# A change to a kernel

A Trainium2 kernel in Tile. Each change is traced through the code before it is run; then its result is given, and at the end why.

## The inputs

From the reference program:

~~~python
D_MODEL = 1024
BATCH = 1
SEQ = 2048
DEPTH = 1
GRID_W = 64
CTX_LEN = 256
N_MIXERS = 3
EPS = 1e-6
D_FF = -(-8 * D_MODEL // (3 * 256)) * 256
D_RNN = (4 * D_MODEL // 3) // 256 * 256
LRU_BLOCK_W = 128
LRU_BLOCKS = D_RNN // LRU_BLOCK_W
LRU_C = 8.0
CONV_W = 4
CONV_LEFT = 2
NA_HEAD_DIM = 64
NA_HEADS = D_MODEL // NA_HEAD_DIM
WIN_ROWS = 8
WIN_COLS = 16
HG_DK = 128
HG_HEADS = D_MODEL // HG_DK
HG_DV = D_MODEL // HG_HEADS
HG_CHUNK = 64
kernel_name = 'hybrid_rglru_natten_hgrn2_prefix_trunk'
_drawn_inputs = setup_inputs
def setup_inputs(seed: int = 0) -> dict:
    key = jax.random.key(seed)
    ks = iter(jax.random.split(key, 32))
    def nrm(shape, scale):
        return scale * jax.random.normal(next(ks), shape, jnp.float32)
    n_a, n_b, n_c = [len(range(kind, DEPTH, N_MIXERS)) for kind in range(N_MIXERS)]
    u = jax.random.uniform(next(ks), (n_a, 2, D_RNN), jnp.float32, 0.9, 0.999)
    s = u ** (1.0 / LRU_C)
    inp = {}
    inp['x'] = nrm((BATCH, SEQ, D_MODEL), 1.0)
    inp['c'] = nrm((BATCH, D_MODEL), 1.0)
    inp['ctx'] = nrm((BATCH, CTX_LEN, D_MODEL), 1.0)
    inp['c_ctx'] = nrm((D_MODEL,), 1.0)
    inp['mod_w'] = nrm((DEPTH, D_MODEL, 6 * D_MODEL), D_MODEL ** -0.5)
    inp['mod_b'] = nrm((DEPTH, 6 * D_MODEL), 0.02)
    inp['norm_mix_g'] = 1.0 + nrm((DEPTH, D_MODEL), 0.02)
    inp['norm_ffn_g'] = 1.0 + nrm((DEPTH, D_MODEL), 0.02)
    inp['ffn_w_gu'] = nrm((DEPTH, D_MODEL, 2 * D_FF), D_MODEL ** -0.5)
    inp['ffn_w_down'] = nrm((DEPTH, D_FF, D_MODEL), D_FF ** -0.5)
    inp['lru_w_in'] = nrm((n_a, D_MODEL, 2 * D_RNN), D_MODEL ** -0.5)
    inp['lru_conv_w'] = nrm((n_a, CONV_W, D_RNN), CONV_W ** -0.5)
    inp['lru_conv_b'] = nrm((n_a, D_RNN), 0.02)
    inp['lru_gate_w'] = nrm((n_a, 2, 2, LRU_BLOCKS, LRU_BLOCK_W, LRU_BLOCK_W), LRU_BLOCK_W ** -0.5)
    inp['lru_gate_b'] = nrm((n_a, 2, 2, D_RNN), 0.02)
    inp['lru_lambda'] = jnp.log(s) - jnp.log1p(-s)
    inp['lru_w_out'] = nrm((n_a, D_RNN, D_MODEL), D_RNN ** -0.5)
    inp['na_w_qkv'] = nrm((n_b, D_MODEL, 3 * D_MODEL), D_MODEL ** -0.5)
    inp['na_q_norm_g'] = 1.0 + nrm((n_b, NA_HEAD_DIM), 0.02)
    inp['na_k_norm_g'] = 1.0 + nrm((n_b, NA_HEAD_DIM), 0.02)
    inp['na_rpb'] = nrm((n_b, NA_HEADS, 2 * WIN_ROWS - 1, 2 * WIN_COLS - 1), 0.05)
    inp['na_w_o'] = nrm((n_b, D_MODEL, D_MODEL), D_MODEL ** -0.5)
    inp['hg_w_in'] = nrm((n_c, D_MODEL, 5 * D_MODEL), D_MODEL ** -0.5)
    inp['hg_lb_logits'] = nrm((DEPTH, D_MODEL), 0.1)
    inp['hg_norm_g'] = 1.0 + nrm((n_c, HG_DV), 0.02)
    inp['hg_w_o'] = nrm((n_c, D_MODEL, D_MODEL), D_MODEL ** -0.5)
    return inp
def setup_inputs(seed=0):
    import zlib
    import numpy as np
    out = dict(_drawn_inputs(seed))
    spreads = {}
    factors = {'ctx': 3.35, 'norm_mix_g': 3.055, 'norm_ffn_g': 8.0, 'lru_gate_b': 8.0}
    for name, (base, spread) in spreads.items():
        noise = np.random.default_rng([zlib.crc32(name.encode()), seed]).standard_normal(out[name].shape)
        drawn = base * np.exp(spread * noise) if base else spread * noise
        out[name] = __import__('jax').numpy.asarray(drawn.astype(out[name].dtype))
    for name, factor in factors.items():
        out[name] = (out[name] * factor).astype(out[name].dtype)
    return out
~~~

## The kernel

This version passes the check below. Parts that the changes do not touch are left out, as marked.

~~~python
import concourse.bass as bass
import concourse.tile as tile
from concourse import mybir
from concourse.masks import make_identity
F32 = mybir.dt.float32
F32R = mybir.dt.float32r
I32 = mybir.dt.int32
AF = mybir.ActivationFunctionType
ALU = mybir.AluOpType
PSUM = bass.MemoryType.PSUM
P = 128
D = 1024
KD = D // P
R = 1280
NB = R // P
FF = 2816
NF = FF // P
T = 2048
C = 512
NC_ = T // C
TC = 256
# ... lines 22 to 26 left out
    def tile(self, shape, dtype, *, tag, **kw):
        return self.pool[tag].tile(shape, dtype, tag=tag, **kw)
class Trunk:
    def __init__(self, tc, io):
        self.tc, self.nc, self.io = tc, tc.nc, io
# ... lines 32 to 40 left out
    def act(self, out, in_, func, bias=0.0, scale=1.0):
        return self.table(self.nc.scalar.activation(out, in_, func, bias=bias, scale=scale))
    def split_w(self, raw, name, eng_h=None, eng_l=None):
        nc = self.nc
        n = raw.shape[-1]
        pool, b = (self.wp, 3) if n == 1024 else (self.te, 2)
        h = pool.tile([P, n], F32R, tag=f"wh{n}", name=f"wh_{name}", bufs=b)
        l = pool.tile([P, n], F32R, tag=f"wl{n}", name=f"wl_{name}", bufs=b)
        if eng_h == "v":
            nc.vector.tensor_copy(h, raw)
        else:
            nc.scalar.copy(h, raw)
        (eng_l or nc.vector).tensor_tensor(out=l, in0=raw, in1=h.bitcast(F32), op=ALU.subtract)
# ... lines 54 to 60 stand in the diff
            return self.split_w(raw, name, **kw)
    def mm3(self, ps, w, x, first, last, shared=False):
        mm = self.nc.tensor.matmul
        mm(ps, w[0], x[0], start=first, stop=False, skip_group_check=shared)
        mm(ps, w[0], x[1], start=False, stop=False, skip_group_check=shared)
        mm(ps, w[1], x[0], start=False, stop=last, skip_group_check=shared)
    def bank(self, name, n=C):
        t = self.pp.tile([P, C], F32, tag="ps", name=name, bufs=7)
        return t[:, :n]
# ... lines 70 to 78 left out
        for _ in range(3):
# ... lines 80 to 84 left out
    def spread(self, y, name):
        nc = self.nc
        n = y.shape[-1]
        diag = self.sp.tile([P, n, P], F32, tag="diag", name=f"{name}_diag", bufs=1)
        nc.vector.tensor_tensor(
            out=diag, in0=self.ident.unsqueeze(1).broadcast_to((P, n, P)),
            in1=y.unsqueeze(2).broadcast_to((P, n, P)), op=ALU.mult)
# ... lines 92 to 97 stand in the diff
        make_identity(nc, self.ident)
        self.ones = cp.tile([P, P], F32, name="ones")
        nc.vector.memset(self.ones, 1.0)
        def load(key, shape):
            t = cp.tile(list(shape), F32, name=f"c_{key}")
            nc.sync.dma_start(t, io[key])
# ... lines 104 to 112 left out
    def constants_rest(self):
        nc, cp, io = self.nc, self.cp, self.io
        def load(key, shape):
            t = cp.tile(list(shape), F32, name=f"c_{key}")
            nc.sync.dma_start(t, io[key])
            return t
        self.conv_w = load("conv_w", (P, NB, 4))
        self.conv_b = load("conv_b", (P, NB))
        self.gate_b = load("gate_b", (P, 2, 2, NB))
        lam = load("lam", (P, 2 * NB))
        v = nc.vector
        t = lambda s: cp.tile([P, 2 * NB], F32, name=f"sp_{s}")
        m, e, z, z2, p = t("m"), t("e"), t("z"), t("z2"), t("p")
        v.tensor_scalar(out=m, in0=lam, scalar1=-1.0, scalar2=0.0, op0=ALU.mult, op1=ALU.max)
        v.tensor_scalar(out=e, in0=lam, scalar1=-1.0, scalar2=None, op0=ALU.mult)
        v.tensor_tensor(out=e, in0=e, in1=lam, op=ALU.min)
        self.act(e, e, AF.Exp)
        v.tensor_scalar_add(z2, e, 2.0)
        v.reciprocal(z2, z2)
        v.tensor_tensor(out=z, in0=e, in1=z2, op=ALU.mult)
        v.tensor_tensor(out=z2, in0=z, in1=z, op=ALU.mult)
        v.memset(p, 2.0 / 17)
        for k in range(15, 0, -2):
            v.tensor_tensor(out=p, in0=p, in1=z2, op=ALU.mult)
            v.tensor_scalar_add(p, p, 2.0 / k)
        v.tensor_tensor(out=p, in0=p, in1=z, op=ALU.mult)
        v.tensor_tensor(out=p, in0=p, in1=m, op=ALU.add)
        self.c_a = cp.tile([P, 2, NB], F32, name="c_a")
        self.c_t = cp.tile([P, 2, NB], F32, name="c_t")
        v.tensor_scalar_mul(self.c_a.rearrange("p d n -> p (d n)"), p, -LRU_C)
# ... lines 143 to 155 stand in the diff
        sel = self.cp.tile([P, 2], F32, name="sel")
        nc.vector.tensor_tensor(out=sel, in0=self.ident[:, 0:2], in1=self.ident[:, 2:4], op=ALU.add)
        self.mod_st, self.sel = st, sel
# ... lines 159 to 175 stand in the diff
        for i in range(4):
            nc.tensor.matmul(pc[:, i, :], rows[:, i * P : (i + 1) * P], sel,
                             start=(i == 0), stop=(i == 3), skip_group_check=True)
        kb, part = (q // 2) * 4, q % 2
        ks = slice(kb, kb + 4)
        wide = lambda t: t.unsqueeze(2).broadcast_to((P, 4, 2))
        if part == 0:
            nc.vector.tensor_tensor(out=self.B[:, ks, :], in0=pc, in1=wide(self.mod_b[:, ks]), op=ALU.add)
        else:
            nc.vector.tensor_tensor(out=self.A[:, ks, :], in0=pc, in1=wide(self.mb1[:, KD + kb : KD + kb + 4]),
                                    op=ALU.add)
            nc.vector.tensor_tensor(out=self.A[:, ks, :], in0=self.A[:, ks, :], in1=wide(self.g_mix[:, ks]),
                                    op=ALU.mult)
    def mod_rest(self, m):
# ... lines 190 to 196 stand in the diff
        for kk in range(1, KD):
            nc.vector.scalar_tensor_tensor(out=acc, in0=raw[:, kk, :], scalar=self.sc[:, kk, 0:1],
                                           in1=acc, op0=ALU.mult, op1=ALU.add)
        return lambda: self.mod_rest_sum(m, acc)
    def mod_rest_sum(self, m, acc):
        nc = self.nc
        ps = self.pp.tile([P, C], F32, tag="st", name=f"ps_modr{m}", bufs=1)[:, :1]
# ... lines 204 to 210 left out
    def norm1_stats(self, seg):
# ... lines 212 to 214 left out
        for j in range(n):
            t0 = seg * C + j * P
            xt = self.te.tile([P, D], F32, tag="xtok", name=f"xtok{seg}_{j}", bufs=1)
            nc.sync.dma_start(xt, self.io["x"][t0 : t0 + P])
            nc.scalar.activation(xt, xt, AF.Square, accum_out=ss[:, j : j + 1])
        return self.rstd_of(ss, f"rstd{seg}")
    def norm1_first(self, seg):
        nc = self.nc
# ... lines 223 to 237 stand in the diff
            if k:
                sq = self.tp.tile([P, C], F32, tag="g", name=f"sq{seg}_{k}", bufs=2)[:, :n]
            nc.scalar.activation(sq, xs[k], AF.Square)
            if k:
                (nc.vector if seg < 0 else nc.gpsimd).tensor_tensor(out=acc, in0=acc, in1=sq, op=ALU.add)
        return acc, xs
    def norm1_sums(self, seg, acc):
        nc = self.nc
        n = acc.shape[-1] // P
        ps = self.bank(f"ss_ps{seg}", n)
        for j in range(n):
            nc.tensor.matmul(ps[:, j : j + 1], acc[:, j * P : (j + 1) * P], self.ones[:, :1],
                             start=(j == 0), stop=(j == n - 1), skip_group_check=True)
        return self.rstd_of(ps, f"rstd{seg}")
    def norm1_apply(self, seg, bc, xs=None, ks=range(KD)):
        nc = self.nc
        s = 1 if seg < 0 else 0
        n = TC if seg < 0 else C
        out = []
        for k in ks:
            if xs is None:
                xr = self.te.tile([P, C], F32, tag="xr", name=f"xr{seg}_{k}", bufs=3)
                nc.sync.dma_start(xr, self.io["x_t"][seg][:, k, :])
            else:
                xr = xs[k]
# ... lines 263 to 275 stand in the diff
                l = self.hp.tile([P, C], F32R, tag="hx", name=f"hl{seg}_{k}", bufs=self.nh)
            b = self.B[:, k, s : s + 1]
            nc.scalar.activation(h, xr, AF.Identity, bias=b, scale=1.0)
            nc.vector.scalar_tensor_tensor(out=l, in0=xr, scalar=b, in1=h.bitcast(F32),
# ... lines 280 to 296 stand in the diff
        nc = self.nc
        L = TC if seg < 0 else C
        ps = self.bank(f"ps_rec{seg}_{n}", L)
        for k in range(KD):
            ws = slice(k * P, (k + 1) * P)
            self.mm3(ps, (w[0][:, ws], w[1][:, ws]), hx[k], k == 0, k == KD - 1)
        with self.tc.high_priority(offset=150):
            return self.conv(seg, n, ps, L)
    def conv(self, seg, n, ps, L):
        nc = self.nc
        X = self.tp.tile([P, C + 8], F32, tag="X", name=f"X{seg}_{n}", bufs=2)
# ... lines 308 to 319 left out
        u, uh, ul = self.u_tiles(seg, n, w_)
# ... lines 321 to 328 left out
        return dict(seg=seg, n=n, u=u, uh=uh, ul=ul, w=w_, start=start)
    def gate_unit(self, seg, n, w, hx, direct=False):
        nc = self.nc
        ps = self.bank(f"ps_gate{seg}_{n}")
        for k in range(KD):
            ws = slice(k * P, (k + 1) * P)
            self.mm3(ps, (w[0][:, ws], w[1][:, ws]), hx[k], k == 0, k == KD - 1)
        g = self.tp.tile([P, C], F32, tag="g", name=f"g{seg}_{n}", bufs=2)
        if direct:
            self.act(g, ps, AF.Gelu_apprx_tanh)
# ... lines 339 to 400 stand in the diff
                nc.sync.dma_start(self.d_rec[n], hb[:, 2:])
            else:
# ... lines 403 to 413 stand in the diff
        self.d_rec = [self.dp.tile([P, C], F32, name=f"d_rec{n}") for n in range(NB)]
        self.d_rg = [self.dp.tile([P, NB, C], F32, name=f"d_rg{c}") for c in range(NC_)]
        self.d_x1 = [self.dp.tile([P, KD, C], F32, name=f"d_x1{c}") for c in range(NC_)]
# ... lines 417 to 527 stand in the diff
        if t is None:
            t = self.te.tile([P, C], F32, tag="xr", name=f"rec_{n}", bufs=3)
            nc.sync.dma_start(t, self.d_rec[n])
        nc.vector.tensor_tensor(out=g, in0=t, in1=g, op=ALU.mult)
        nc.sync.dma_start(self.d_rg[NC_ - 1][:, n, :], g)
    def rg_parts(self, c, tags):
        nc = self.nc
        rg = []
        for n in range(NB):
            raw = self.temp(tags, "rgr", f"rgr{c}_{n}")
# ... lines 538 to 541 left out
                h, l = (self.hp.tile([P, C], F32R, tag="h2", name=f"rg{s}{c}_{n}", bufs=20) for s in "hl")
# ... lines 543 to 546 left out
    def x1_of(self, c, d, ps, ts, acc, tags):
        nc = self.nc
        n = ts.stop - ts.start
        x1 = self.temp(tags, "x1", f"x1_{c}_{d}_{ts.start}")[:, :n]
# ... lines 551 to 555 left out
    def square_sum(self, c, d, x1, acc, tags):
# ... lines 557 to 560 left out
        else:
            sq = self.temp(tags, "sq", f"sq{c}_{d}")[:, :n]
            nc.scalar.activation(sq, x1, AF.Square)
            nc.vector.tensor_tensor(out=acc, in0=acc, in1=sq, op=ALU.add)
    def bc_of(self, c, acc, name):
        nc = self.nc
        n = acc.shape[-1] // P
        ps = self.pp.tile([P, C], F32, tag="st", name=f"ss_ps{name}", bufs=1)[:, :n]
        for j in range(n):
            nc.tensor.matmul(ps[:, j : j + 1], acc[:, j * P : (j + 1) * P], self.ones[:, :1],
# ... lines 571 to 579 stand in the diff
            ps = [self.bank(f"ps_wo{c}_{dg}{i}") for i in range(4)]
            for np_ in range(NB // 2):
                w = self.unit(self.io["w_out"][dg, np_], f"wo{c}_{dg}{np_}")
                for i in range(4):
                    for j in range(2):
                        n = 2 * np_ + j
                        ws = slice(j * C + i * P, j * C + (i + 1) * P)
# ... lines 587 to 590 left out
    def w_out_halves(self, c, rg, tags, beside):
# ... lines 592 to 594 left out
        for t in range(2):
            ts = slice(t * H, (t + 1) * H)
            acc = both[:, ts]
            ps = [self.bank(f"ps_wo{c}_{t}{i}") for i in range(4)]
            for np_ in range(NB // 2):
                ws2 = [self.unit(self.io["w_out"][dg, np_], f"wo{c}_{t}{dg}{np_}") for dg in range(2)]
                for d in range(KD):
                    for j in range(2):
                        n = 2 * np_ + j
                        w = ws2[d // 4]
                        ws = slice(j * C + (d % 4) * P, j * C + (d % 4 + 1) * P)
# ... lines 606 to 609 left out
            for i in range(KD // 2):
                two = self.temp(tags, "x1", f"x1_{c}_{i}_{t}")[:, :].rearrange("p (d t) -> p d t", d=2)
                nc.sync.dma_start(two, self.io["x_t"][c][:, 2 * i : 2 * i + 2, ts])
                for e in range(2):
                    d, x1 = 2 * i + e, two[:, e, :]
# ... lines 615 to 620 left out
    def norm2(self, c, k, h, l, ts, bc):
        nc = self.nc
        n = ts.stop - ts.start
        x1 = self.tp.tile([P, C], F32, tag="x1", name=f"x1n_{c}_{k}_{ts.start}", bufs=self.nx)[:, :n]
# ... lines 625 to 632 left out
        return tuple(self.hp.tile([P, C], F32R, tag="h2", name=f"h2{s}{c}_{k}", bufs=20) for s in "hl")
    def up_mm(self, c, f, ab, ps, h2, t=None):
        w = self.unit(self.io["gu"][f, ab], f"gu{c}_{f}_{ab}_{t}")
        ts = slice(0, C) if t is None else slice(t * C // 2, (t + 1) * C // 2)
        for k in range(KD):
            ws = slice(k * P, (k + 1) * P)
# ... lines 639 to 642 left out
        s = self.tp.tile([P, C], F32, tag="silu", name=f"silu{c}_{f}", bufs=2)
# ... lines 644 to 650 left out
    def ffn_up(self, c, h2, after, second_half=None):
# ... lines 652 to 669 left out
    def ffn_down(self, c, a, after=None):
        nc, io = self.nc, self.io
        for dg in range(2):
            ps = [self.bank(f"ps_dn{c}_{dg}{i}") for i in range(4)]
            for fp in range(NF // 2):
                w = self.unit(io["down"][dg, fp], f"dn{c}_{dg}{fp}")
                for i in range(4):
                    for j in range(2):
                        f = 2 * fp + j
                        ws = slice(j * C + i * P, j * C + (i + 1) * P)
                        self.mm3(ps[i], (w[0][:, ws], w[1][:, ws]), a[f], f == 0, f == NF - 1)
                if after:
                    after(dg, fp)
            for i in range(4):
                d = 4 * dg + i
                x1 = self.tp.tile([P, C], F32, tag="x1", name=f"x1o_{c}_{d}", bufs=self.nx)
                nc.sync.dma_start(x1, self.d_x1[c][:, d, :])
                nc.vector.scalar_tensor_tensor(out=x1, in0=ps[i], scalar=self.modv[:, 24 + d : 25 + d], in1=x1,
                                               op0=ALU.mult, op1=ALU.add)
# ... lines 689 to 698 stand in the diff
        def beside_out(t, np_):
            if t == 1 and np_ == 1:
                half.append(self.bc_of(top, half[0], f"{top}_0"))
            if t == 1 and np_ >= 2:
                for k in range(3 * (np_ - 2), min(3 * (np_ - 1), KD)):
                    self.norm2(top, k, *h2[k], slice(0, H), half[1])
        for acc in self.w_out_halves(top, self.rg_parts(top, T2), T2, beside_out):
            half.append(acc)
        acc1 = half[-1]
        def second_half():
            bc1 = self.bc_of(top, acc1, f"{top}_1")
            for k in range(KD):
                self.norm2(top, k, *h2[k], slice(H, C), bc1)
        for c in range(top, -1, -1):
            def beside_up(f, c=c):
                for g in sums:
                    g()
# ... lines 716 to 729 stand in the diff
                    k = fp - 3
                    h2.append(self.h2_tiles(c - 1, k))
                    self.norm2(c - 1, k, *h2[k], slice(0, C), bc[0])
            self.ffn_down(c, a, beside_down)
    def run(self):
        tc = self.tc
        with (
            tc.tile_pool(name="cp", bufs=1) as self.cp,
            tc.tile_pool(name="sp", bufs=2) as self.sp,
            tc.tile_pool(name="dp", bufs=1, space=bass.MemoryType.DRAM) as self.dp,
            tc.tile_pool(name="pp", bufs=1, space=PSUM) as self.pp,
            tc.tile_pool(name="wp", bufs=3) as self.wp,
        ):
            with (
                tc.tile_pool(name="s1a", bufs=1) as pa,
                tc.tile_pool(name="s1b", bufs=1) as pb,
# ... lines 746 to 753 stand in the diff
                tc.tile_pool(name="t2", bufs=1, reuse_waits="tile") as self.tp,
                tc.tile_pool(name="act", bufs=1, reuse_waits="tile") as self.ap_,
                tc.tile_pool(name="h2", bufs=1, reuse_waits="tile") as self.hp,
            ):
                self.te = self.tp
                self.sweep2()
def kernel(**inputs):
# ... lines 761 to 770 left out
    def wrow(a):
        m = a.shape[0] // P
        return a.reshape(m // 2, 2, P, 2, C).transpose(3, 0, 2, 1, 4).reshape(2, m // 2, P, 2 * C)
    arrays = {
        "x": x,
        "ctx": v["ctx"][0],
# ... lines 777 to 783 stand in the diff
        "g_ffn": cols(v["norm_ffn_g"][0]),
        "w_gate": wcol(w_in[:, :R]),
        "w_rec": wcol(w_in[:, R:]),
        "gate_w": v["lru_gate_w"][0].transpose(2, 3, 0, 1, 4).reshape(NB, P, 4 * P),
        "conv_w": v["lru_conv_w"][0].reshape(4, NB, P).transpose(2, 1, 0),
# ... lines 789 to 797 left out
    io = {k: nc.dram_tensor(f"in_{k}", a.shape, F32, kind="ExternalInput").ap() for k, a in arrays.items()}
    io["out"] = nc.dram_tensor("out_t", (NC_, P, KD, C), F32, kind="ExternalOutput").ap()
# ... lines 800 to 804 left out
~~~

## The check

Each version is built for the chip and then run in the instruction-level simulator with its race detector on. The run must end, and the outputs must be finite and agree with the reference within bounds. A version can fail by a data race, a semaphore race, a deadlock, NaN or inf, wrong values, a read of memory that it has not written, or a refusal by the build. The simulator fills memory that was never written with NaN and refuses most reads of bytes that still belong to an earlier tile. Tile gives a tile its slot at its first write; tiles of one tag take their slots in the order in which the code first writes them, while other ready work may be reordered; a deadlock over slots is found when the kernel is built. The race detector takes semaphore waits and drains, with what follows from them, as order. Queue order serves between TensorE's matmuls and transposes, except in the row-tile case below; on another engine it does not order a compute instruction's write after an earlier compute instruction's read, whatever the distance. It also counts as data races, when nothing orders them, two engines on one PSUM bank and 32-partition quadrant, reads included; two matmuls from different row tiles of one tiling mode into one bank and quadrant; and two Pool instructions in which different Q7 cores both read or both write the same 16 partitions, the cores being counted from each operand's start partition. A wait on an engine's compute instruction covers its earlier compute instructions. Most reads of SBUF or PSUM bytes last written under another tensor's name are refused, padding included.

## Change 1, to the kernel above

~~~diff
--- before.py
+++ after.py
@@ -54,7 +54,7 @@
         return h, l
     def unit(self, src, name, **kw):
         n = src.shape[-1]
-        pool, b = (self.wp, 4) if n == 1024 else (self.te, 1)
+        pool, b = (self.wp, 3) if n == 1024 else (self.te, 1)
         with self.tc.high_priority(offset=self.w_off):
             raw = pool.tile([P, n], F32, tag=f"raw{n}", name=f"raw_{name}", bufs=b)
             self.nc.sync.dma_start(raw, src)
@@ -92,6 +92,11 @@
         ps = self.bank(f"{name}_bc", n * P)
         nc.tensor.matmul(ps, self.ones, diag.rearrange("p n t -> p (n t)"), start=True, stop=True)
         return ps
+    def bc_sbuf(self, ps, name):
+        n = ps.shape[-1]
+        bc = self.sp.tile([P, C], F32, tag="bc", name=f"bc{name}", bufs=2)[:, :n]
+        self.nc.scalar.copy(bc, ps)
+        return bc
     def constants(self):
         nc, cp, io = self.nc, self.cp, self.io
         self.ident = cp.tile([P, P], F32, name="ident")
@@ -143,13 +148,14 @@
         v.tensor_scalar_mul(self.c_t.rearrange("p d n -> p (d n)"), p, 0.5 * LRU_C)
         self.state = cp.tile([P, 2, NB], F32, name="state")
         self.halo = cp.tile([P, NB, 4], F32, name="halo")
+        self.edge = cp.tile([P, NB, 3, 2], F32, name="edge")
     def mod_first(self):
         nc = self.nc
         self.A = self.cp.tile([P, KD, 2], F32, name="A_mix")
         self.B = self.cp.tile([P, KD, 2], F32, name="B_mix")
-        z = self.tp.tile([P, KD, P], F32, tag="a", name="mod_z", bufs=self.ng)
+        z = self.wp.tile([P, KD, P], F32, tag="raw1024", name="mod_z", bufs=3)
         nc.gpsimd.memset(z, 0.0)
-        st = self.tp.tile([P, KD, P], F32R, tag="r", name="mod_st", bufs=self.ng)
+        st = self.te.tile([P, KD, P], F32R, tag="xtok", name="mod_st", bufs=1)
         nc.vector.tensor_copy(z[:, :, 0:2], self.sc)
         nc.vector.tensor_copy(st, z)
         nc.vector.tensor_tensor(out=st[:, :, 2:4], in0=self.sc, in1=st[:, :, 0:2].bitcast(F32), op=ALU.subtract)
@@ -159,17 +165,15 @@
     def mod_quarter(self, q):
         nc, st, sel = self.nc, self.mod_st, self.sel
         ps = self.bank(f"ps_mod{q}")
-        for kp in range(KD // 2):
-            u = q * 4 + kp
-            tag, pool, b = (("raw1024", self.wp, 4), ("i", self.tp, self.ng), ("a", self.tp, self.ng))[u % 3]
-            raw = pool.tile([P, 2 * C], F32, tag=tag, name=f"raw_modf{u}", bufs=b)
-            nc.sync.dma_start(raw, self.io["mod_f"][q, kp])
-            h, l = self.split_w(raw, f"modf{u}")
-            for j in range(2):
-                k = 2 * kp + j
-                for w in (h, l):
-                    nc.tensor.matmul(ps, st[:, k, :], w[:, j * C : (j + 1) * C],
-                                     start=(k == 0 and w is h), stop=(k == KD - 1 and w is l))
+        for k in range(KD):
+            raw = self.tp.tile([P, C], F32, tag="i", name=f"raw_modf{q}_{k}", bufs=self.ni)
+            nc.sync.dma_start(raw, self.io["mod_f"][q, k])
+            h = self.tp.tile([P, C], F32R, tag="a", name=f"wh_modf{q}_{k}", bufs=self.na)
+            l = self.tp.tile([P, C], F32R, tag="a", name=f"wl_modf{q}_{k}", bufs=self.na)
+            nc.scalar.copy(h, raw)
+            nc.vector.tensor_tensor(out=l, in0=raw, in1=h.bitcast(F32), op=ALU.subtract)
+            for w in (h, l):
+                nc.tensor.matmul(ps, st[:, k, :], w, start=(k == 0 and w is h), stop=(k == KD - 1 and w is l))
         rows = self.tp.tile([P, C], F32, tag="g", name=f"mod_rows{q}", bufs=2)
         nc.scalar.copy(rows, ps)
         pc = self.pp.tile([P, C], F32, tag="st", name=f"ps_modc{q}", bufs=1)[:, :8].rearrange("p (i s) -> p i s", s=2)
@@ -190,7 +194,7 @@
         nc = self.nc
         if m == 2 * KD:
             self.modv = self.cp.tile([P, 32], F32, name="modv")
-        raw = self.wp.tile([P, KD, P], F32, tag="raw1024", name=f"raw_mod{m}", bufs=4)
+        raw = self.wp.tile([P, KD, P], F32, tag="raw1024", name=f"raw_mod{m}", bufs=3)
         nc.sync.dma_start(raw, self.io["mod_w"][m])
         acc = self.te.tile([P, P], F32, tag="macc", name=f"macc{m}", bufs=2)
         nc.vector.tensor_scalar_mul(acc, raw[:, 0, :], self.sc[:, 0, 0:1])
@@ -223,15 +227,14 @@
         n = TC if seg < 0 else C
         src = self.io["ctx_t"] if seg < 0 else self.io["x_t"][seg]
         xs = []
-        for k in range(0, KD, 2):
+        w = C // n
+        for k in range(0, KD, w):
             if seg < 0:
-                t = self.te.tile([P, 2, n], F32, tag="u", name=f"xc{k}", bufs=self.nu)
-            elif k < 6:
-                t = self.tp.tile([P, 2, n], F32, tag="r", name=f"x0_{k}", bufs=self.ng)
+                t = self.te.tile([P, w, n], F32, tag="u", name=f"xc{k}", bufs=self.nu)
             else:
-                t = self.te.tile([P, 2, n], F32, tag="xtok", name=f"x0_{k}", bufs=1)
-            nc.sync.dma_start(t, src[:, k : k + 2, :])
-            xs += [t[:, 0, :], t[:, 1, :]]
+                t = self.tp.tile([P, w, n], F32, tag="r", name=f"x0_{k}", bufs=self.nr)
+            nc.sync.dma_start(t, src[:, k : k + w, :])
+            xs += [t[:, j, :] for j in range(w)]
         acc = self.tp.tile([P, C], F32, tag="X", name=f"acc{seg}", bufs=2)[:, :n]
         for k in range(KD):
             sq = acc
@@ -263,13 +266,7 @@
             nc.vector.scalar_tensor_tensor(out=xr, in0=xr, scalar=self.A[:, k, s : s + 1], in1=bc,
                                            op0=ALU.mult, op1=ALU.mult)
             if seg < 0:
-                if k >= 6:
-                    hl = self.te.tile([P, 2, TC], F32R, tag="xr", name=f"hc{k}", bufs=3)
-                elif k % 2 == 0:
-                    two = self.tp.tile([P, 2, 2, TC], F32R, tag="ria"[k // 2], name=f"hc{k}", bufs=self.ng)
-                    hl = two[:, 0]
-                else:
-                    hl = two[:, 1]
+                hl = self.hp.tile([P, 2, TC], F32R, tag="hx", name=f"hc{k}", bufs=self.nh)
                 h, l = hl[:, 0, :], hl[:, 1, :]
             else:
                 h = self.hp.tile([P, C], F32R, tag="hx", name=f"hh{seg}_{k}", bufs=self.nh)
@@ -280,17 +277,19 @@
                                            op0=ALU.add, op1=ALU.subtract)
             out.append((h, l))
         return out
-    def slot(self, tag, seg, n, w, dt=F32, dirs=None):
-        width = C + 2
-        shape = [P, width] if dirs is None else [P, 2, width]
-        pool, bufs = (self.te, self.nu) if dirs is None else (self.tp, self.ng)
+    def slot(self, tag, seg, n, w, dt=F32):
         if seg >= 0:
-            t = pool.tile(shape, dt, tag=tag, name=f"{tag}{seg}_{n}", bufs=bufs)
-            return t[:, :w] if dirs is None else t[:, :, :w]
-        shape = [P, 2, TC] if dirs is None else [P, 2, 2, TC]
+            return self.te.tile([P, C + 2], dt, tag=tag, name=f"{tag}{seg}_{n}", bufs=self.nu)[:, :w]
         if n % 2 == 0:
-            self.packed[tag] = pool.tile(shape, dt, tag=tag, name=f"{tag}c_{n}", bufs=bufs)
+            self.packed[tag] = self.te.tile([P, 2, TC], dt, tag=tag, name=f"{tag}c_{n}", bufs=self.nu)
         return self.packed[tag][:, n % 2]
+    def gate_slot(self, tag, seg, n, d, w):
+        bufs = dict(r=self.nr, i=self.ni, a=self.na)[tag]
+        if seg >= 0:
+            return self.tp.tile([P, C + 2], F32, tag=tag, name=f"{tag}{seg}_{n}_{d}", bufs=bufs)[:, :w]
+        if d == 0:
+            self.packed[tag] = self.tp.tile([P, 2, TC], F32, tag=tag, name=f"{tag}c_{n}", bufs=bufs)
+        return self.packed[tag][:, d]
     def u_tiles(self, seg, n, w):
         return (self.slot("u", seg, n, w), self.slot("uh", seg, n, w, F32R), self.slot("ul", seg, n, w, F32R))
     def rec_unit(self, seg, n, w, hx):
@@ -339,62 +338,62 @@
             return g
         nc.scalar.copy(g, ps)
         nc.sync.dma_start(self.d_g[n][:, seg * C : (seg + 1) * C], g)
-    def z_units(self, units):
-        gw = {}
+    def z_unit(self, U, gw):
+        nc = self.nc
+        seg, w, n = U["seg"], U["w"], U["n"]
+        U["dirs"] = (0,) if 0 <= seg < NC_ - 1 else (0, 1)
+        cuts = [(0, w)] if w <= C else [(0, w - TC), (w - TC, w)]
+        U["r"], U["i"] = [], []
+        for d in range(2):
+            r = self.gate_slot("r", seg, n, d, w)
+            i = self.gate_slot("i", seg, n, d, w)
+            U["r"].append(r)
+            U["i"].append(i)
+            for q, dst in ((1, i), (0, r)):
+                ws = slice((2 * d + q) * P, (2 * d + q + 1) * P)
+                wg = (gw[0][:, ws], gw[1][:, ws])
+                for a, b in cuts:
+                    ps = self.bank(f"ps_z{seg}_{n}_{d}{q}_{a}", b - a)
+                    self.mm3(ps, wg, (U["uh"][:, a:b], U["ul"][:, a:b]), True, True)
+                    self.act(dst[:, a:b], ps, AF.Sigmoid, bias=self.gate_b[:, d, q, n : n + 1])
+            nc.gpsimd.tensor_tensor(out=i, in0=i, in1=U["u"], op=ALU.mult)
+            s0 = U["start"]
+            if d not in U["dirs"]:
+                nc.sync.dma_start(self.d_ab[n][:, 0, s0 : s0 + w], r)
+                nc.sync.dma_start(self.d_ab[n][:, 1, s0 : s0 + w], i)
+            elif d == 1 and seg == NC_ - 1:
+                nc.gpsimd.tensor_copy(self.edge[:, n, 0, :], r[:, 0:2])
+                nc.gpsimd.tensor_copy(self.edge[:, n, 1, :], i[:, 0:2])
+    def a_tables(self, units):
         for U in units:
-            w, n = U["w"], U["n"]
-            if n not in gw:
-                gw[n] = self.unit(self.io["gate_w"][n], f"gw{U['seg']}_{n}", eng_h="v", eng_l=self.nc.gpsimd)
-            r = self.slot("r", U["seg"], n, w, dirs=2)
-            i = self.slot("i", U["seg"], n, w, dirs=2)
-            U["r"], U["i"] = r, i
-            cuts = [(0, w)] if w <= C else [(0, w - TC), (w - TC, w)]
-            for d in range(2):
-                for q, dst in ((0, r), (1, i)):
-                    ws = slice((2 * d + q) * P, (2 * d + q + 1) * P)
-                    wg = (gw[n][0][:, ws], gw[n][1][:, ws])
-                    for a, b in cuts:
-                        ps = self.bank(f"ps_z{U['seg']}_{n}_{d}{q}_{a}", b - a)
-                        self.mm3(ps, wg, (U["uh"][:, a:b], U["ul"][:, a:b]), True, True)
-                        self.act(dst[:, d, a:b], ps, AF.Sigmoid, bias=self.gate_b[:, d, q, n : n + 1])
-    def a_tables(self, units):
-        nc = self.nc
+            n = U["n"]
+            U["a"] = []
+            for d in U["dirs"]:
+                a, r = self.gate_slot("a", U["seg"], n, d, U["w"]), U["r"][d]
+                U["a"].append(a)
+                self.act(a, r, AF.Exp, scale=self.c_a[:, d, n : n + 1])
+                self.act(r, r, AF.Tanh, scale=self.c_t[:, d, n : n + 1])
         for U in units:
-            n, w = U["n"], U["w"]
-            a = self.slot("a", U["seg"], n, w, dirs=2)
-            U["a"] = a
-            for d in range(2):
-                self.act(a[:, d, :], U["r"][:, d, :], AF.Exp, scale=self.c_a[:, d, n : n + 1])
-                self.act(U["r"][:, d, :], U["r"][:, d, :], AF.Tanh, scale=self.c_t[:, d, n : n + 1])
-            nc.gpsimd.tensor_tensor(out=U["i"], in0=U["i"],
-                                    in1=U["u"].unsqueeze(1).broadcast_to((P, 2, w)), op=ALU.mult)
-        for U in units:
-            self.act(U["r"], U["r"], AF.Sqrt)
+            for d in U["dirs"]:
+                self.act(U["r"][d], U["r"][d], AF.Sqrt)
     def a_unit(self, U):
         nc = self.nc
         seg, n, w, s0 = U["seg"], U["n"], U["w"], U["start"]
-        a, r = U["a"], U["r"]
-        nc.vector.scalar_tensor_tensor(out=r, in0=a, scalar=1.0, in1=r, op0=ALU.add, op1=ALU.mult)
-        nc.vector.tensor_tensor(out=r, in0=r, in1=U["i"], op=ALU.mult)
-        h = U["i"][:, 0, :]
-        init = 0.0 if seg < 0 else self.state[:, 0, n : n + 1]
-        nc.vector.tensor_tensor_scan(out=h, data0=a[:, 0, :], data1=r[:, 0, :], initial=init,
-                                     op0=ALU.mult, op1=ALU.add)
+        for d in U["dirs"]:
+            a, r, i = U["a"][d], U["r"][d], U["i"][d]
+            nc.vector.scalar_tensor_tensor(out=r, in0=a, scalar=1.0, in1=r, op0=ALU.add, op1=ALU.mult)
+            nc.vector.tensor_tensor(out=r, in0=r, in1=i, op=ALU.mult)
+            step = 1 - 2 * d
+            nc.vector.tensor_tensor_scan(out=i[:, ::step], data0=a[:, ::step], data1=r[:, ::step],
+                                         initial=0.0 if seg < 0 else self.state[:, d, n : n + 1],
+                                         op0=ALU.mult, op1=ALU.add)
+        h, hb = U["i"]
         if seg < NC_ - 1:
             nc.gpsimd.tensor_copy(self.state[:, 0, n : n + 1], h[:, w - 1 : w])
         if seg < 0:
-            h2 = U["i"][:, 1, :]
-            nc.vector.tensor_tensor_scan(out=h2[:, ::-1], data0=a[:, 1, ::-1], data1=r[:, 1, ::-1],
-                                         initial=0.0, op0=ALU.mult, op1=ALU.add)
-            nc.gpsimd.tensor_copy(self.state[:, 1, n : n + 1], h2[:, 0:1])
+            nc.gpsimd.tensor_copy(self.state[:, 1, n : n + 1], hb[:, 0:1])
         elif seg == NC_ - 1:
-            e = slice(s0, s0 + 64)
-            nc.sync.dma_start(self.d_hf[n][:, e], h[:, :64])
-            nc.sync.dma_start(self.d_ab[n][:, 0, e], a[:, 1, :64])
-            nc.sync.dma_start(self.d_ab[n][:, 1, e], r[:, 1, :64])
-            hb = U["i"][:, 1, :]
-            nc.vector.tensor_tensor_scan(out=hb[:, ::-1], data0=a[:, 1, ::-1], data1=r[:, 1, ::-1],
-                                         initial=self.state[:, 1, n : n + 1], op0=ALU.mult, op1=ALU.add)
+            nc.gpsimd.tensor_copy(self.edge[:, n, 2, :], h[:, 0:2])
             nc.gpsimd.tensor_copy(self.state[:, 1, n : n + 1], hb[:, 2:3])
             nc.vector.tensor_tensor(out=hb[:, 2:], in0=hb[:, 2:], in1=h[:, 2:], op=ALU.add)
             if n < NB - 4:
@@ -403,11 +402,9 @@
                 self.rec[n] = hb[:, 2:]
         else:
             nc.sync.dma_start(self.d_hf[n][:, s0 : s0 + w], h)
-            nc.sync.dma_start(self.d_ab[n][:, 0, s0 : s0 + w], a[:, 1, :])
-            nc.sync.dma_start(self.d_ab[n][:, 1, s0 : s0 + w], r[:, 1, :])
     def sweep1(self):
         nc, io = self.nc, self.io
-        self.nu, self.ng, self.nh = 5, 4, 24
+        self.nu, self.nr, self.ni, self.na, self.nh = 5, 9, 9, 6, 24
         self.d_g = [self.dp.tile([P, T], F32, name=f"d_g{n}") for n in range(NB)]
         self.d_hf = [self.dp.tile([P, T], F32, name=f"d_hf{n}") for n in range(NB)]
         self.d_ab = [self.dp.tile([P, 2, T], F32, name=f"d_ab{n}") for n in range(NB)]
@@ -417,111 +414,136 @@
         self.packed, self.rec = {}, {}
         self.constants()
         self.mod_first()
-        self.mod_quarter(0)
         acc, xs = {}, {}
         acc[-1], xs[-1] = self.norm1_first(-1)
+        acc[0], xs[0] = self.norm1_first(0)
+        self.mod_quarter(0)
+        y = {s: self.norm1_sums(s, acc[s]) for s in (-1, 0)}
         self.mod_quarter(1)
-        yc = self.norm1_sums(-1, acc[-1])
-        acc[0], xs[0] = self.norm1_first(0)
-        self.mod_quarter(2)
-        bc = {-1: self.spread(yc, "n1c")}
-        y0 = self.norm1_sums(0, acc[0])
+        bc = {s: self.bc_sbuf(self.spread(y[s], f"n1_{s}"), f"n1_{s}") for s in (-1, 0)}
         low, high = range(KD // 2), range(KD // 2, KD)
-        hx = {-1: self.norm1_apply(-1, bc[-1], xs[-1], low)}
-        self.mod_quarter(3)
-        bc[0] = self.spread(y0, "n1_0")
-        hx[0] = self.norm1_apply(0, bc[0], xs[0], low)
-        hx[-1] += self.norm1_apply(-1, bc[-1], xs[-1], high)
-        hx[0] += self.norm1_apply(0, bc[0], xs[0], high)
-        self.constants_rest()
+        hx = {s: self.norm1_apply(s, bc[s], xs[s], low) for s in (-1, 0)}
         jobs = []
+        ends = {}
         for p in range(NC_):
-            sizes = [2] * 5 if p == 0 else [3, 3, 3, 1]
-            ends = [sum(sizes[: i + 1]) - 1 for i in range(len(sizes))]
-            last = p == NC_ - 1
-            gates = 0
-            for n in range(NB):
-                jobs.append(("rec", p, n))
-                if n - 1 in ends:
-                    jobs.append(("z", p, n - 1))
-                if n == 0 and p > 0:
-                    jobs.append(("z", p - 1, NB - 1))
-                if not last or n % 2:
-                    jobs.append(("gate", p, gates))
+            sizes = [5, 5] if 0 < p < NC_ - 1 else [3, 3, 3, 1]
+            ends[p] = [sum(sizes[: i + 1]) - 1 for i in range(len(sizes))]
+            if p < NC_ - 1:
+                for n in range(NB):
+                    jobs.append(("rec", p, n))
+                    if n:
+                        jobs += [("gate", p, n - 1), ("z", p, n - 1)]
+                jobs += [("gate", p, NB - 1), ("z", p, NB - 1)]
+            else:
+                jobs += [("rec", p, 0), ("rec", p, 1)]
+                gates = 0
+                for n in range(2, NB):
+                    jobs += [("rec", p, n), ("z", p, n - 2)]
+                    if n % 2 == 0:
+                        jobs.append(("gate", p, gates))
+                        gates += 1
+                for n in (NB - 2, NB - 1):
+                    jobs += [("gate", p, gates), ("z", p, n)]
                     gates += 1
-            if last:
-                jobs += [("gate", p, n) for n in range(gates, NB - 3)]
-                jobs.append(("z", p, NB - 1))
-                jobs += [("gate", p, n) for n in range(NB - 3, NB)]
+                jobs += [("gate", p, n) for n in range(gates, NB)]
         work = [j for j in jobs if j[0] != "z"]
         W, ahead = {}, 0
+        def fetch(upto):
+            nonlocal ahead
+            while ahead < len(work) and ahead <= upto:
+                k, p, n = work[ahead]
+                W[work[ahead]] = self.unit(io["w_rec" if k == "rec" else "w_gate"][n], f"{k}{p}_{n}",
+                                           eng_h="v", eng_l=nc.gpsimd)
+                ahead += 1
+        self.w_off = 0
+        fetch(1)
+        self.mod_quarter(2)
+        self.mod_quarter(3)
+        for s in (-1, 0):
+            hx[s] += self.norm1_apply(s, bc[s], xs[s], high)
+        self.constants_rest()
         rest = list(range(2 * KD, 5 * KD))
+        spans = (range(2, 9), range(1, 7), range(1, 7), range(0, 5))
         pend, sums = [], []
         y = None
         for job in jobs:
             kind, p, n = job
             self.w_off = 0 if job == jobs[0] else 200
             if kind != "z":
-                at = work.index(job)
-                while ahead < len(work) and ahead <= at + 2:
-                    k2, p2, n2 = work[ahead]
-                    W[work[ahead]] = self.unit(io["w_rec" if k2 == "rec" else "w_gate"][n2], f"{k2}{p2}_{n2}",
-                                               eng_h="v", eng_l=nc.gpsimd)
-                    ahead += 1
+                fetch(work.index(job) + 2)
             if kind == "rec":
                 w = W.pop(job)
                 for s in ([-1, 0] if p == 0 else [p]):
                     pend.append(self.rec_unit(s, n, w, hx[s]))
                 if p < NC_ - 1 and n == 5:
                     y = self.norm1_stats(p + 1)
-                if p < NC_ - 1 and n == 8:
-                    hx[p + 1] = self.norm1_apply(p + 1, self.spread(y, f"n1_{p + 1}"))
+                if p < NC_ - 1 and n == 8 + (p == 0):
+                    b = self.bc_sbuf(self.spread(y, f"n1_{p + 1}"), f"n1_{p + 1}")
+                    hx[p + 1] = self.norm1_apply(p + 1, b)
                 for f in sums:
                     f()
                 sums = []
-                for _ in range(1 + n % 2):
-                    if 0 < p < NC_ - 1 and rest:
-                        sums.append(self.mod_rest(rest.pop(0)))
+                if n in spans[p]:
+                    sums.append(self.mod_rest(rest.pop(0)))
             elif kind == "gate":
-                direct = p == NC_ - 1 and n >= NB - 3
+                direct = p == NC_ - 1 and n >= NB - 4
                 g = self.gate_unit(p, n, W.pop(job), hx[p], direct)
                 if direct:
                     self.rg_last(n, g)
             else:
-                units = [U for U in pend if (max(U["seg"], 0), U["n"]) <= (p, n)]
-                pend = [U for U in pend if (max(U["seg"], 0), U["n"]) > (p, n)]
-                self.z_units(units)
-                self.a_tables(units)
+                gw = self.unit(io["gate_w"][n], f"gw{p}_{n}", eng_h="v", eng_l=nc.gpsimd)
+                units = [U for U in pend if (max(U["seg"], 0), U["n"]) == (p, n)]
                 for U in units:
-                    self.a_unit(U)
-                if (p, n) == (NC_ - 1, NB - 1):
-                    for n2 in range(NB - 3):
-                        g = self.te.tile([P, C], F32, tag="u", name=f"g3_{n2}", bufs=self.nu)
+                    self.z_unit(U, gw)
+                if n in ends[p]:
+                    units = [U for U in pend if (max(U["seg"], 0), U["n"]) <= (p, n)]
+                    pend = [U for U in pend if (max(U["seg"], 0), U["n"]) > (p, n)]
+                    self.a_tables(units)
+                    for U in units:
+                        self.a_unit(U)
+                if p == NC_ - 1 and n >= NB - 2:
+                    for n2 in range(5) if n == NB - 2 else range(5, NB - 4):
+                        g = self.te.tile([P, C + 2], F32, tag="u", name=f"g3_{n2}", bufs=self.nu)[:, :C]
                         nc.sync.dma_start(g, self.d_g[n2][:, (NC_ - 1) * C :])
                         self.act(g, g, AF.Gelu_apprx_tanh)
                         self.rg_last(n2, g)
     def temp(self, tags, key, name, two=False):
         tag, bufs = tags[key]
         return self.tp.tile([P, 2, C] if two else [P, C], F32, tag=tag, name=name, bufs=bufs)
-    def a_back(self, c, n, tags):
-        nc = self.nc
-        cs = slice(c * C, (c + 1) * C)
-        ab = self.temp(tags, "ab", f"ab{c}_{n}", two=True)
-        hf = self.temp(tags, "hfr", f"hfr{c}_{n}")
-        g = self.temp(tags, "gr", f"gr{c}_{n}")
-        nc.sync.dma_start(ab, self.d_ab[n][:, :, cs])
-        nc.sync.dma_start(hf, self.d_hf[n][:, cs])
-        nc.sync.dma_start(g, self.d_g[n][:, cs])
-        self.act(g, g, AF.Gelu_apprx_tanh)
-        hb = ab[:, 1, :]
-        st = self.state[:, 1, n : n + 1]
-        nc.vector.tensor_tensor_scan(out=hb[:, ::-1], data0=ab[:, 0, ::-1], data1=ab[:, 1, ::-1],
-                                     initial=st, op0=ALU.mult, op1=ALU.add)
-        if c > 0:
-            nc.vector.tensor_copy(st, hb[:, 0:1])
-        nc.vector.tensor_tensor(out=hf, in0=hf, in1=hb, op=ALU.add)
-        nc.vector.tensor_tensor(out=hf, in0=hf, in1=g, op=ALU.mult)
-        nc.sync.dma_start(self.d_rg[c][:, n, :], hf)
+    def back_load(self, c, n, tags):
+        nc = self.nc
+        end = C - 2 if c == NC_ - 2 else C
+        cs = slice(c * C, c * C + end)
+        t = {k: self.temp(tags, "ld", f"{k}{c}_{n}") for k in ("br", "bi", "bh", "bg")}
+        srcs = (self.d_ab[n][:, 0], self.d_ab[n][:, 1], self.d_hf[n])
+        for j, (k, src) in enumerate(zip(("br", "bi", "bh"), srcs)):
+            nc.sync.dma_start(t[k][:, :end], src[:, cs])
+            if end < C:
+                nc.vector.tensor_copy(t[k][:, end:], self.edge[:, n, j, :])
+        nc.sync.dma_start(t["bg"], self.d_g[n][:, c * C : (c + 1) * C])
+        t["ba"] = self.temp(tags, "ld", f"ba{c}_{n}")
+        return t
+    def back(self, c, units, tags):
+        nc = self.nc
+        for n, t in units:
+            self.act(t["bg"], t["bg"], AF.Gelu_apprx_tanh)
+        for n, t in units:
+            self.act(t["ba"], t["br"], AF.Exp, scale=self.c_a[:, 1, n : n + 1])
+            self.act(t["br"], t["br"], AF.Tanh, scale=self.c_t[:, 1, n : n + 1])
+        for n, t in units:
+            self.act(t["br"], t["br"], AF.Sqrt)
+        for n, t in units:
+            a, r, i, hf, g = (t[k] for k in ("ba", "br", "bi", "bh", "bg"))
+            nc.vector.scalar_tensor_tensor(out=r, in0=a, scalar=1.0, in1=r, op0=ALU.add, op1=ALU.mult)
+            nc.vector.tensor_tensor(out=r, in0=r, in1=i, op=ALU.mult)
+            st = self.state[:, 1, n : n + 1]
+            nc.vector.tensor_tensor_scan(out=i[:, ::-1], data0=a[:, ::-1], data1=r[:, ::-1],
+                                         initial=st, op0=ALU.mult, op1=ALU.add)
+            if c > 0:
+                nc.vector.tensor_copy(st, i[:, 0:1])
+            nc.vector.tensor_tensor(out=hf, in0=hf, in1=i, op=ALU.add)
+            nc.vector.tensor_tensor(out=hf, in0=hf, in1=g, op=ALU.mult)
+            nc.sync.dma_start(self.d_rg[c][:, n, :], hf)
     def rg_last(self, n, g):
         nc = self.nc
         t = self.rec.get(n)
@@ -571,9 +593,7 @@
                              start=(j == 0), stop=(j == n - 1), skip_group_check=True)
         y = self.rstd_of(ps, f"rstd2_{name}")
         bps = self.spread(y, f"n2_{name}")
-        bc = self.sp.tile([P, C], F32, tag="bc", name=f"bc{name}", bufs=2)[:, : n * P]
-        nc.scalar.copy(bc, bps)
-        return bc
+        return self.bc_sbuf(bps, name)
     def w_out(self, c, rg, tags):
         acc = self.temp(tags, "acc", f"acc{c}")
         for dg in range(2):
@@ -689,10 +709,10 @@
                 nc.sync.dma_start(io["out"][c][:, d, :], x1)
     def sweep2(self):
         self.nx = 3
-        T2 = dict(ab=("ab", 1), hfr=("ld", 5), gr=("ld", 5), rgr=("ld", 5), x1=("x1", self.nx), sq=("silu", 2),
+        T2 = dict(ld=("ld", 10), rgr=("ld", 10), x1=("x1", self.nx), sq=("silu", 2),
                   acc=("acc", 1))
         top = NC_ - 1
-        sums = []
+        sums, loads = [], {}
         h2 = [self.h2_tiles(top, k) for k in range(KD)]
         H = C // 2
         half = []
@@ -716,14 +736,25 @@
                 sums.clear()
                 if c == top and 12 <= f < 12 + KD:
                     sums.append(self.mod_rest(5 * KD + f - 12))
-                if c > 0 and f in (6, 12):
-                    for n in range(5):
-                        self.a_back(c - 1, (f // 6 - 1) * 5 + n, T2)
+                if c == top:
+                    for n in range(NB):
+                        if f == 4 + n * 9 // 5:
+                            self.back(c - 1, [(n, loads.pop(n))], T2)
+                        if f == 3 + n * 9 // 5:
+                            loads[n] = self.back_load(c - 1, n, T2)
             a = self.ffn_up(c, h2, beside_up, second_half if c == top else None)
             if c > 0:
                 acc = self.w_out(c - 1, self.rg_parts(c - 1, T2), T2)
                 h2, bc = [], []
             def beside_down(dg, fp, c=c):
+                if c > 1:
+                    s = dg * (NF // 2) + fp
+                    for m in range(5):
+                        if s == 4 * m + 3:
+                            self.back(c - 2, [(n, loads.pop(n)) for n in (2 * m, 2 * m + 1)], T2)
+                        if s == 4 * m + 1:
+                            for n in (2 * m, 2 * m + 1):
+                                loads[n] = self.back_load(c - 2, n, T2)
                 if c > 0 and dg == 0 and fp == 2:
                     bc.append(self.bc_of(c - 1, acc, f"{c - 1}"))
                 if c > 0 and dg == 0 and 3 <= fp < 3 + KD:
@@ -746,8 +777,8 @@
                 tc.tile_pool(name="s1c", bufs=1) as pc,
                 tc.tile_pool(name="s1d", bufs=1) as pd,
             ):
-                groups = (("raw512", "wh512", "wl512", "macc", "xtok", "uh", "ul"), ("r", "a"), ("hx",),
-                          ("xr", "u", "i", "X", "g"))
+                groups = (("raw512", "wh512", "wl512", "macc", "xtok", "uh", "ul", "X", "u"), ("hx",), ("r", "a"),
+                          ("i", "xr", "g"))
                 self.te = self.tp = self.hp = ByTag((pa, pb, pc, pd), groups)
                 self.sweep1()
             with (
@@ -777,7 +808,7 @@
         "x_t": tm(x, C),
         "ctx_t": tm(v["ctx"][0], TC)[0],
         "cc": np.stack([cols(v["c"][0]), cols(v["c_ctx"])], axis=2),
-        "mod_f": v["mod_w"][0][:, : 2 * D].reshape(4, 2, P, 2, 2, C).transpose(4, 3, 0, 2, 1, 5).reshape(4, 4, P, 2 * C),
+        "mod_f": v["mod_w"][0][:, : 2 * D].reshape(KD, P, 2, 2, C).transpose(3, 2, 0, 1, 4).reshape(4, KD, P, C),
         "mod_w": wcol(v["mod_w"][0]).reshape(48, P, KD, P),
         "mod_b": cols(v["mod_b"][0]),
         "g_mix": cols(v["norm_mix_g"][0]),
~~~

### Trace

1. Hunks in order.
- `unit`: `raw1024` 4 to 3 slots.
- `bc_sbuf`: copies a PSUM spread into `sp` tag `bc`, 2 slots.
- `edge` [P, NB, 3, 2] added. `mod_z` moves to `raw1024`, `mod_st` to `xtok`.
- `mod_quarter`: 8 single-k loads in `i`, halves in `a`; `mod_f` relaid.
- `norm1_first`: segment 0 takes 8 `r` tiles; context takes 4 `u` tiles. `hc` tiles move to `hx`.
- `gate_slot`: one tile per direction, `nr, ni, na` = 9, 9, 6.
- `z_units` becomes `z_unit`; `d_ab` now holds raw sigmoid r and i*u for segments 0 to 2.
- `a_tables`, `a_unit`: only `U["dirs"]`. Job order, `spans` and `fetch` are new.
- `a_back` becomes `back_load` and `back`; `ld` 5 to 10, `ab` dropped. Pool groups change.

2. Does the relaid `mod_f` keep its meaning? Old order: (half, part, kp, P, j, C). New: reshape (KD, P, 2, 2, C), transpose (3, 2, 0, 1, 4) = (half, part, k, P, C). `q` = half*2+part both times, agreeing with `kb, part = (q // 2) * 4, q % 2`. `start` falls on k=0 with h, `stop` on k=7 with l. Same sums.

3. Startup slots. `mod_st` holds the only `xtok` slot through quarter 3; the next `xtok` write is `norm1_stats` at p=0, n=5, later. `acc` tiles fill both `X` slots until `norm1_sums`, before any `rec_unit`. `xs[-1]` takes 4 of 5 `u`, `xs[0]` 8 of 9 `r`, both dead after the high applies, before the first job. `hx`: 8 `hc` + 16 = 24 = `nh`. Low applies use A and B for k 0..3, made by quarters 0 and 1; high ones come after 2 and 3. `bc` holds two broadcasts in two slots. `w_off` is set before the first `fetch`. Both y values are now live together; the `rstd_of` tags are left out, but the spread of y[-1] needs nothing of y[0], so even one slot would drain.

4. Gate slots. p=0, groups 3,3,3,1: per n one context `r` tile plus two for segment 0, 9 at most; `a` 2 per n, 6 = `na`. p=1 and 2, groups of 5: five d=0 tiles held, d=1 tiles freed by their DMAs to `d_ab`, so ten tiles pass nine slots; `a` needs 5. p=3: 6 of each per group. `rec[n]` for n 6..8 keeps three `i` tiles while n=9 takes two: 5 of 9. `u` per p=0 step: two segment tiles plus at most two packed context tiles, 4 of 5; p=3 lags by two, 3 of 5. Everything is freed by earlier code.

5. `hx` at the p=0 handover: n=9 (`8 + (p == 0)`) applies segment 1. `rec_unit(-1, 9)` ran just above, so 8 slots are free; the other 8 belong to segment 0 until `gate` (0, 9), which is later code. Could this be a cycle? `gate` 8, `z` 8 and `gate` 9 need `W`, `g`, `ps`, `r`, `i` and `a` among others, none behind the blocked tiles; `xr` and the `bc` tile are behind them, and nobody there uses either. `fetch` at gate 9 wants a third `wh1024` slot, freed by gate 8. `norm1_apply` calls `nc.scalar.activation` directly, not `self.act`, so the printed lines give it no table ordering. Gate 9 runs and frees the slots.

6. Last sweep-1 order. p=3: rec 0, rec 1; then rec n, z n-2, gates 0..3 at n=2,4,6,8; gate 4, z 8; gate 5, z 9; gates 6..9 direct. The g3 loop at n=8 reads `d_g` 0..4, at n=9 reads 5: each gate precedes. `d_rec` 0..5 was written at z 2 and z 5; `rec[6..9]` exists before gate 6. `work` keeps pop order, and three live weights fit `wh1024`. `spans` total 7+6+6+5 = 24, exactly `rest`, and the last closure runs at rec (3, 5).

7. Are the two boundary columns right? `hb[:, 2:]` being stored as chunk 3 shows segment 3 starts at 1534. Chunk 2 then loads 510 columns (1024..1533) and fills two from `edge`. Slot 0 is copied from r before `a_tables` overwrites it, slot 1 from i after the Pool multiply, slot 2 from h after the scan. All are Pool copies over 128 partitions from partition 0, written for every n. The initial state is `hb[:, 2:3]`, position 1536, so the reverse scan from 1535 is continuous. Chunks 0 and 1 read positions below 1024, all covered by segments 0 to 2.

8. Does `back` equal the old arithmetic? Exp with `c_a[:, 1]`, Tanh with `c_t[:, 1]`, Sqrt, (a+1)*r, then *i: the sequence formerly run before the store. The reverse scan writes i while reading a and r, distinct tiles. `a_unit` for d=1 scans with `initial=0.0` for context and `state[:, 1]` for segment 3, as before; the overwrite of that state comes later and Tile tracks it.

9. Sweep-2 calls. Top: load at f=3+9n//5 (3,4,6,...,19), back one later (4,...,20). Below top: s = 11*dg+fp, loads at 1,5,9,13,17, backs at 3,...,19. c=3 down makes chunk 1, c=2 down chunk 0, each before its `rg_parts`. `ld`: two units have 8 loads plus 2 `ba` first written in `back`: 10. Whether `ffn_up` calls `after` at f=3 and 20 for the top chunk is in left-out lines.

10. Space, bytes per partition, 32-byte padding. Sweep 1: first group 50720, `hx` 49152, r+a 31200, i+xr+g 28960, `wp` 36864 = 196896; the old layout gives 200608, so this is smaller. Sweep 2 grows: `ld` 10240 to 20480 and `ab` 4096 gone is +6144, `wp` -4096, `edge` +256. Total: `wp` 36864, ld 20480, x1 6144, silu 4096, acc 2048, macc 1024, act 44*2048 = 90112 (if 44 slots, one pair per f), h2 40960, diag+bc 6144 = 207872. Constants come to about 3550, giving 211422 against about 212,800. The small `rstd_of` tiles are left out; about 1400 bytes remain for them. Narrow, but it closes.

11. Legality. Pool touches only SBUF (`i`, `u`, `edge`, weights). `bc_sbuf` reads PSUM on ScalarE. Every `raw1024` site printed says 3. The new groups name the same fifteen tags as the old. PSUM tags still total 7+1 banks.

12. Forecast: no printed line yields a fault. The riskiest new access is the read of `edge` for chunk 2, closed by the copies of `r[:, 0:2]` and `i[:, 0:2]` in `z_unit` before `a_tables`. The residual risk is sweep-2 space, then the unseen `after` calls. A pass is expected.

Verdict before the run: it passes the check (chance of passing: 80 in 100).

### Result

The version passed the check.

## Why change 1 passed

A near version produced NaN or inf:

~~~text
NonfiniteError: d_g6_87 has 65536 nan elements, 100%
~~~

From that version to this one:

~~~diff
--- before.py
+++ after.py
@@ -487,5 +487,5 @@
                     sums.append(self.mod_rest(rest.pop(0)))
             elif kind == "gate":
-                direct = p == NC_ - 1 and n >= NB - 3
+                direct = p == NC_ - 1 and n >= NB - 4
                 g = self.gate_unit(p, n, W.pop(job), hx[p], direct)
                 if direct:
@@ -503,5 +503,5 @@
                         self.a_unit(U)
                 if p == NC_ - 1 and n >= NB - 2:
-                    for n2 in range(5) if n == NB - 2 else range(5, NB - 3):
+                    for n2 in range(5) if n == NB - 2 else range(5, NB - 4):
                         g = self.te.tile([P, C + 2], F32, tag="u", name=f"g3_{n2}", bufs=self.nu)[:, :C]
                         nc.sync.dma_start(g, self.d_g[n2][:, (NC_ - 1) * C :])
~~~

The delicate place is the end of the last pass of `sweep1`. The gelu reload of `d_g` runs inside the `z` jobs, while some gates are still queued. For p = 3 the order is: gates 0 to 3 beside `rec` 2, 4, 6, 8; then gate 4, `z` 8, gate 5, `z` 9, and gates 6 to 9.

`z` 9 reloads `range(5, NB - 4)`, which is 5 alone, and gate 5 has just stored it. Gates 6 to 9 are direct by `n >= NB - 4`: their chunk-3 values go straight to `rg_last` and need no `d_g`.

The near version used `NB - 3` in both lines. Gate 6 then stored `d_g[6]` only after `z` 9 had read its chunk-3 columns. The message fits: `d_g6` is all NaN in 65536 elements, 128 x 512, the size of that read. The rule comes from the code's order together with the check's NaN fill: dependencies follow the order in which accesses are written, so a later store cannot feed an earlier read.

The kernel before the change also had `NB - 3`. It was protected by `jobs += [("gate", p, n) for n in range(gates, NB - 3)]`, placed before `("z", p, NB - 1)`.

On a chip. No chip run of this version is shown, and a pass in the simulator leaves that open.

The trace in hindsight. The forecast was right. Step 6 decided it: it listed the last pass in order, found reads of `d_g` 0..4 and 5 with each gate ahead, and had `rec[6..9]` ready before gate 6. Step 12 named the `edge` read as the riskiest access instead, but step 6 had closed the real one.



The pass settles step 10's narrow `sweep2` space, where the `rstd_of` tiles and the 44 `act` slots were unseen or assumed, and step 9's doubt whether `ffn_up` calls `after` at f = 3 and 20. It also settles the `hx` handover of step 5 for the builder.

To carry over. When jobs are reordered around a DRAM scratch, list for each reader's index range the job that stores that index, and check that the direct-path bound and the reload bound both match the new order.
